# A change to a kernel

A Trainium2 kernel in raw Bass. Each change is traced through the code before it is run; then its result is given, and at the end why.

## The inputs

From the reference program:

~~~python
D_MODEL = 1024
BATCH = 1
SEQ = 512
DEPTH = 2
DEC_BATCH = 8
DEC_SEQ = 8
PAST_LEN = 2048
PAGE_SIZE = 128
HEAD_DIM = 64
N_MIXERS = 4
H_A = D_MODEL // (N_MIXERS * HEAD_DIM)
H_B = D_MODEL // (N_MIXERS * HEAD_DIM)
H_C = D_MODEL // (N_MIXERS * HEAD_DIM)
H_D = D_MODEL // (N_MIXERS * HEAD_DIM)
MIX_WIDTH = (H_A + H_B + H_C + H_D) * HEAD_DIM
DK_B = HEAD_DIM // 2
GLA_RANK = 16
GLA_TAU = 16.0
CHUNK = 64
Q_BLOCK = 128
ROPE_THETA = 500000.0
ROPE_DIMS = HEAD_DIM // 4
DILATIONS = ((128, 1), (512, 4), (2048, 16))
MAX_WINDOW = 2048
SB_BIAS_INIT = -6.0
D_FF = 2 * D_MODEL
EPS = 1e-6
PROJ_SIZES = (
    H_A * HEAD_DIM, H_A * HEAD_DIM, H_A * HEAD_DIM, H_A, H_A, H_A * HEAD_DIM,
    H_B * DK_B, H_B * DK_B, H_B * HEAD_DIM, H_B * HEAD_DIM, GLA_RANK,
    H_C * HEAD_DIM, H_C * HEAD_DIM, H_C * HEAD_DIM,
    H_D * HEAD_DIM, H_D * HEAD_DIM, H_D * HEAD_DIM,
)
N_IN = sum(PROJ_SIZES)
kernel_name = "hybrid_mlstm_gla_dilated_stickbreak_decoder_step"
~~~

The reference program's inputs, by name, type and shape:

~~~text
x_prompt: float32 [1, 512, 1024]
x_sample: float32 [8, 8, 1024]
cache_sb_k: float32 [2, 160, 128, 4, 64]
cache_sb_v: float32 [2, 160, 128, 4, 64]
page_table: int32 [8, 16]
cache_win_k: float32 [2, 8, 2048, 4, 64]
cache_win_v: float32 [2, 8, 2048, 4, 64]
state_mlstm_c: float32 [2, 8, 4, 64, 64]
state_mlstm_n: float32 [2, 8, 4, 64]
state_mlstm_m: float32 [2, 8, 4]
state_gla_s: float32 [2, 8, 4, 32, 64]
g_ffn1_pre: float32 [2, 1024]
w_ffn1_in: float32 [2, 1024, 4096]
w_ffn1_out: float32 [2, 2048, 1024]
g_ffn1_post: float32 [2, 1024]
g_mix_pre: float32 [2, 1024]
w_in: float32 [2, 1024, 3352]
b_ig: float32 [2, 4]
b_fg: float32 [2, 4]
g_head_a: float32 [2, 256]
w_gla_a2: float32 [2, 16, 128]
b_gla_a: float32 [2, 128]
g_head_b: float32 [2, 256]
b_sb: float32 [2, 4]
w_out: float32 [2, 1024, 1024]
g_mix_post: float32 [2, 1024]
g_ffn2_pre: float32 [2, 1024]
w_ffn2_in: float32 [2, 1024, 4096]
w_ffn2_out: float32 [2, 2048, 1024]
g_ffn2_post: float32 [2, 1024]
~~~

## The kernel

This version passes the check below. Parts that the changes do not touch are left out, as marked.

~~~python
from contextlib import ExitStack, contextmanager
import numpy as np
import concourse.bass as bass
from concourse import mybir
ALU = mybir.AluOpType
ACT = mybir.ActivationFunctionType
AX = mybir.AxisListType
F32 = mybir.dt.float32
I32 = mybir.dt.int32
F32R = mybir.dt.float32r
D_MODEL = 1024
SEQ = 512
DEPTH = 2
DEC_BATCH = 8
DEC_SEQ = 8
PAST_LEN = 2048
PAGE = 128
N_PAGES = PAST_LEN // PAGE
N_POOL = DEC_BATCH * N_PAGES * 5 // 4
HD = 64
H = 4
DK_B = HD // 2
RANK = 16
TAU = 16.0
CHUNK = 64
D_FF = 2 * D_MODEL
EPS = 1e-6
ROPE_HALF = HD // 8
THETA = 500000.0
DILATIONS = ((128, 1), (512, 4), (2048, 16))
NEG = -1e30
P = 128
KC = D_MODEL // P
W4 = H * HD
NS = DEC_BATCH * DEC_SEQ
NT = SEQ + NS
PT_TILES = SEQ // P
TILES = PT_TILES + 1
ROWS = [P] * PT_TILES + [NS]
HALF = NT // 2
FF = D_FF // P
SIZES = (W4, W4, W4, H, H, W4, H * DK_B, H * DK_B, W4, W4, RANK, W4, W4, W4, W4, W4, W4)
NAMES = ("aq", "ak", "av", "ai", "af", "ao", "bq", "bk", "bv", "bg", "blr", "cq", "ck", "cv", "dq", "dk", "dv")
COL = {n: sum(SIZES[:i]) for i, n in enumerate(NAMES)}
N_IN = sum(SIZES)
# ... lines 46 to 51 stand in the diff
    return slice(t * P, t * P + ROWS[t])
PARTS = ((slice(0, P), slice(0, PT_TILES)), (slice(0, NS), slice(PT_TILES, TILES)))
def constants():
    f = np.float32
    c = {}
    c["ident"] = np.eye(P, dtype=f)
    p = np.arange(P)
    u = np.arange(SEQ)
    def log_count(delta):
        n = sum(((delta >= 0) & (delta <= w) & (delta % d == 0)).astype(np.int64) for w, d in DILATIONS)
        return np.where(n > 0, np.log(np.maximum(n, 1)), NEG).astype(f)
    c["win_mask"] = log_count(p[:, None] + (SEQ - P) - u[None, :])
    c["strict_mask"] = np.where(p[:, None] > p[None, :], 0, NEG).astype(f)
    c["turned_mask"] = np.where(p[None, :] >= p[:, None], 0, NEG).astype(f)
    c["gla_mask"] = ((p[None, :] >= p[:, None]) & (p[None, :] // CHUNK == p[:, None] // CHUNK)).astype(f)
    s = np.arange(NS)
    same = s[:, None] // DEC_SEQ == s[None, :] // DEC_SEQ
    ok = same & (s[None, :] >= s[:, None])
    c["s_turned_mask"] = np.where(ok, 0, NEG).astype(f)
    c["s_gla_mask"] = ok.astype(f)
# ... lines 72 to 81 stand in the diff
    mine = (g[:, None, None] * SG + rs[None, :, None]) == (s // DEC_SEQ)[None, None, :]
    delta = (rq[:, None] - (s % DEC_SEQ)[None, :])[None]
    c["s_win_new"] = np.where(mine, log_count(delta), NEG).astype(f).transpose(1, 0, 2).copy()
    c["s_sb_new"] = np.where(mine & (delta > 0), 0, NEG).astype(f).transpose(1, 0, 2).copy()
    c["head_cols"] = np.repeat((rh[:, None] == np.arange(H)[None, :]), HD, axis=1).astype(f)
    c["gather_rows"] = ((rs * DEC_SEQ + rq)[:, None] == np.arange(SG * DEC_SEQ)[None, :]).astype(f)
    c["pair_head"] = np.stack([(np.arange(H)[None, :] == 2 * pr + (p // HD)[:, None]) for pr in range(2)],
                              1).astype(f)
    c["bias_rows"] = (np.arange(H)[:, None] == rh[None, :]).astype(f)
    c["head_rows"] = np.repeat(np.eye(H, dtype=f)[:, :, None], P, axis=2)
    first = (np.arange(NT) >= SEQ) & ((np.arange(NT) - SEQ) % DEC_SEQ == 0)
    c["keep_a"] = np.repeat(np.where(first, 0, 1)[None], H, 0).astype(f)
    c["cut_a"] = np.repeat(np.where(first, NEG, 0)[None], H, 0).astype(f)
    start = first | ((np.arange(NT) < SEQ) & (np.arange(NT) % CHUNK == 0))
    c["keep_b"] = np.repeat(np.where(start, 0, 1)[None], P, 0).astype(f)
    q = np.arange(DEC_BATCH // 2)
    req = 2 * q[None, :] + (p // HD)[:, None]
    c["pair_tokens"] = (req[:, :, None] == (s // DEC_SEQ)[None, None, :]).astype(f)
    c["pair_last"] = ((req.T[None] * DEC_SEQ + DEC_SEQ - 1) == s[:, None, None]).astype(f)
    c["token_request"] = ((s // DEC_SEQ)[:, None] == np.arange(DEC_BATCH)[None, :]).astype(f)
    c["request_tokens"] = np.repeat(c["token_request"].T[None], P, 0).copy()
    c["gla_head"] = ((p // DK_B)[:, None] == np.arange(H)[None, :]).astype(f)
    c["gla_cols"] = np.repeat(c["gla_head"], HD, axis=1)
    inv = np.float32(THETA) ** (-np.arange(ROPE_HALF, dtype=f) / np.float32(ROPE_HALF))
    pos = np.concatenate([np.arange(SEQ), PAST_LEN + np.arange(NS) % DEC_SEQ, np.zeros(P - NS)]).astype(f)
    ang = (pos[:, None] * inv[None, :].astype(f)).astype(f)
    for name, fn in (("cos", np.cos), ("sin", np.sin)):
        c[name] = fn(ang).astype(f).reshape(TILES, P, ROPE_HALF).transpose(1, 0, 2).copy()
    return c
RESIDENT = ("ident",)
@contextmanager
def stage(nc, name, sems):
    with ExitStack() as st:
        S = dict(**{s: st.enter_context(nc.semaphore(f"{name}_{s}")) for s in sems.split()})
        st2 = ExitStack()
        def sb(n, shape, dt=F32):
            return st.enter_context(nc.sbuf_tensor(f"{name}_{n}", shape, dt))
        with st2:
            block = st2.enter_context(nc.Block())
# ... lines 121 to 128 left out
def stepper(eng, sem):
    n = [0]
    def step(ins):
        n[0] += 1
        ins.then_inc(sem, 1)
        eng.wait_ge(sem, n[0])
# ... lines 135 to 161 left out
PRE_SEMS = "pre_gain_loaded squares_done rms_done inv_done normed turned h_hi h_lo "
# ... lines 163 to 171 left out
def pre_scalar(act, E, S, B):
    for t, r in enumerate(ROWS):
# ... lines 174 to 184 left out
def pre_vector(dve, E, S, B):
    dve.wait_ge(S["rms_done"], 1)
    dve.reciprocal(B["inv"][:, :], B["rms"][:, :]).then_inc(S["inv_done"], 1)
    dve.wait_ge(S["inv_done"], 1)
# ... lines 189 to 201 left out
def pre_tensor(pe, E, S, B):
    for t, r in enumerate(ROWS):
# ... lines 204 to 216 left out
def post_sync(sp, S, W, w, l, nk, base):
    wv = w[bass.ds(l, 1)].rearrange("o (k p) n -> p (o k) n", p=P)
    for q, (h, k) in enumerate(post_chunks(nk)):
# ... lines 220 to 226 left out
def post_tensor(pe, E, S, W, a_hi, a_lo, nk, base):
    for q, (h, k) in enumerate(post_chunks(nk)):
# ... lines 229 to 231 left out
        for kk in range(4):
            for t, r in enumerate(ROWS):
# ... lines 234 to 254 left out
def post_wait(eng, S, h, t, nk, base):
    if t < TILES - 1:
        eng.wait_ge(S["half_done"], (TILES - 1) * h + t + 1)
    else:
        eng.wait_ge(S["chunk_done"], base + (h + 1) * nk // 4)
def post_scalar(act, E, S, W, y, scratch, rms, nk, base, weight):
# ... lines 261 to 268 left out
    for t, r in enumerate(ROWS):
# ... lines 270 to 276 left out
def post_vector(dve, E, S, W, y, gain, rms, inv, nk, base):
# ... lines 278 to 286 left out
    for t, r in enumerate(ROWS):
# ... lines 288 to 290 left out
    for t, r in enumerate(ROWS):
# ... lines 292 to 390 left out
BLOCKS = (
# ... lines 392 to 404 left out
def project(nc, E, M, l, g_pre, w_in, O):
# ... lines 406 to 408 left out
    with stage(nc, "pr", sems) as (S, sb, block):
# ... lines 410 to 412 left out
        units = []
        for b, (kind, parts) in enumerate(BLOCKS):
            if kind == "turned":
                width = sum(n for _, _, n in parts)
                units += [(b, kind, m, half) for m in range(width // P) for half in range(2)]
                if b == 1:
                    units += [(b, "gates", 0, half) for half in range(2)]
            else:
                units += [(b, kind, t, 0) for t in range(TILES)]
        first_tile = {0: AQ, 1: BQ, 2: DQ}
        numbers = [[n for n, u in enumerate(units) if u[0] == b] for b in range(len(BLOCKS))]
        chunks = 2 * len(BLOCKS)
        @block.sync
        def _(sp):
            sp.dma_start(B["gain"][:], layer_row(g_pre, l)).then_inc(S["pre_gain_loaded"], 16)
            for b, (kind, parts) in enumerate(BLOCKS):
                for hc in range(2):
# ... lines 430 to 434 left out
                    if b == 1:
                        (at, src, width), = parts
                        sp.dma_start(dst[:, :, at:at + width], w_v[:, cs, src:src + width]).then_inc(raw_sem(S, hc), 16)
# ... lines 438 to 441 left out
                    else:
                        if len(parts) == 1:
                            (at, src, width), = parts
                            parts = ((at, src, width // 2), (at + width // 2, src + width // 2, width // 2))
                        for at, src, width in parts:
                            sp.dma_start(dst[:, :, at:at + width], w_v[:, cs, src:src + width]).then_inc(
                                raw_sem(S, hc), 16)
            sp.wait_ge(S["act_out"], (len(units) + 1) // 2)
            sp.wait_ge(S["dve_out"], len(units) // 2)
            n = 0
            for src, pn, sn in ((M["DKV"][:, :, 0:W4], "p_sb_k", "s_sb_k"), (M["DKV"][:, :, W4:], "p_sb_v", "s_sb_v"),
# ... lines 453 to 455 left out
                sp.dma_start(po, src[:, 0:PT_TILES, :]).then_inc(S["stored"], 16)
                sp.dma_start(so, src[:NS, PT_TILES, :]).then_inc(S["stored"], 16)
                n += 2
            sp.wait_ge(S["stored"], 16 * n)
        def raw_count(n):
            return 16 * sum(4 if b == 1 else 2 for b in range(n // 2 + 1))
        @block.tensor
        def _(pe):
            pre_tensor(pe, E, S, B)
            for n in range(chunks):
# ... lines 466 to 468 left out
                for u in numbers[b]:
                    _, kind, m, half = units[u]
# ... lines 471 to 473 left out
                    for c in range(KH):
                        cc = KH * hc + c
                        if kind == "rows":
                            out = E["ps"][:ROWS[m], u % 8, 0:512]
                            ops = (B["hi"][:, cc, tok(m)], B["lo"][:, cc, tok(m)], hi[:, c, :], lo[:, c, :])
                        else:
                            cols = slice(m * P, (m + 1) * P)
                            if kind == "gates":
# ... lines 482 to 488 left out
        def unit_wait(eng, u):
            b = units[u][0]
            if u == numbers[b][-1]:
                eng.wait_ge(S["chunk_done"], 2 * b + 2)
            else:
                eng.wait_ge(S["unit_done"], u + 1 - b)
        def copies(n):
            b, kind, m, half = units[n]
            hs = slice(half * HALF, (half + 1) * HALF)
            bank = E["ps"][:, n % 8, :]
            if kind == "turned":
# ... lines 500 to 502 left out
            if kind == "gates":
# ... lines 504 to 514 left out
        def _(act):
# ... lines 516 to 519 left out
            for n in range(2, chunks + 2):
                if n < chunks:
# ... lines 522 to 524 left out
                if n % 2 == 1:
                    for u in numbers[(n - 2) // 2]:
                        if u % 2 == 0:
                            unit_wait(act, u)
                            for out, src, scale in copies(u):
                                ins = act.activation(out, src, ACT.Copy, scale=scale)
                            ins.then_inc(S["act_out"], 1)
        @block.vector
        def _(dve):
# ... lines 534 to 537 left out
            for n in range(2, chunks + 2):
                if n < chunks:
                    split_vector(dve, S, W, n % 2, n)
                if n % 2 == 1:
                    for u in numbers[(n - 2) // 2]:
                        if u % 2 == 1:
                            unit_wait(dve, u)
                            for out, src, scale in copies(u):
                                if scale == 1.0:
                                    ins = dve.tensor_copy(out, src)
                                else:
                                    ins = dve.tensor_scalar(out, src, scale, None, ALU.mult)
# ... lines 550 to 575 left out
def head_tensor(pe, E, S, h, bank):
    pe.wait_ge(S["head_gated"], len(PARTS))
    for t, r in enumerate(ROWS):
# ... lines 579 to 584 left out
def head_scalar_out(act, E, M, S, chunk, bank):
    for t, r in enumerate(ROWS):
# ... lines 587 to 592 left out
def mlstm(nc, E, M, l, I, O, C):
# ... lines 594 to 598 left out
    with stage(nc, "ml", sems) as (S, sb, block):
# ... lines 600 to 613 left out
        c0 = sb("c0", [P, 4, H, HD + 1])
# ... lines 615 to 642 left out
        np_ = sb("np", [H, HD])
# ... lines 644 to 649 left out
        def _(sp):
# ... lines 651 to 663 left out
            for j in range(2):
                for h in range(H):
                    sp.dma_start(c0[j * HD:(j + 1) * HD, :, h, 0:HD], cv[j, h]).then_inc(S["state"], 16)
# ... lines 667 to 677 left out
            for j in range(2):
                for h in range(H):
                    sp.dma_start(cw[j, h], c0[j * HD:(j + 1) * HD, :, h, 0:HD]).then_inc(S["stored"], 16)
# ... lines 681 to 688 left out
        units = [(h, c) for h in range(H) for c in range(TILES)]
# ... lines 690 to 694 left out
        def _(dve):
# ... lines 696 to 726 left out
            step(dve.tensor_copy(c0[:, :, :, HD], ps[:, 7, 16:32].rearrange("p (q h) -> p q h", q=4)))
# ... lines 728 to 743 left out
            for u, (h, c) in enumerate(units):
# ... lines 745 to 753 left out
            for h in range(H):
                dve.wait_ge(S["out_copied"], H)
                dve.tensor_tensor(c0[:, :, h, :], c0[:, :, h, :],
# ... lines 757 to 759 left out
                dve.tensor_tensor(c0[:, :, h, :], c0[:, :, h, :],
                                  ps[:, h % 2, 0:4 * (HD + 1)].rearrange("p (q e) -> p q e", q=4), ALU.add).then_inc(S["s_state_added"], 1)
            for rs, ts in PARTS:
# ... lines 763 to 767 left out
                for h in range(H):
                    nt = ts.stop - ts.start
                    step(dve.tensor_tensor(hA[rs, ts, h * HD:(h + 1) * HD], oc[rs, h, ts, 0:HD],
                                           den2[rs, ts, h].unsqueeze(2).to_broadcast([rs.stop, nt, HD]), ALU.mult))
            dve.wait_ge(S["gains"], 16)
            dve.wait_ge(S["gate_done"], 2)
            for rs, ts in PARTS:
                nt = ts.stop - ts.start
                step(dve.tensor_tensor(M["AO"][rs, ts, :], M["AO"][rs, ts, :],
                                       gain[rs].unsqueeze(1).to_broadcast([rs.stop, nt, W4]), ALU.mult))
            head_vector(dve, S, HB, hA, M["AO"])
        @block.scalar
        def _(act):
# ... lines 781 to 791 left out
            for u, (h, c) in enumerate(units):
# ... lines 793 to 813 left out
        def _(pe):
            pe.wait_ge(S["exps_done"], 3)
            n = TILES * H
            for k, row in enumerate((wrow, ws, em)):
                for t, r in enumerate(ROWS):
# ... lines 819 to 829 left out
            def scores(u):
                h, c = units[u]
# ... lines 832 to 842 left out
            def outputs(u):
                h, c = units[u]
# ... lines 845 to 854 left out
                else:
# ... lines 856 to 858 left out
                    for q in range(4):
                        mm = pe.matmul(out, qm[:, h, q, :], c0[:, q, h, :], start=False, stop=(q == 3),
# ... lines 861 to 863 left out
            for u in range(len(units) + 1):
                if u < len(units):
# ... lines 866 to 875 left out
            pe.wait_ge(S["weights_done"], len(units))
# ... lines 877 to 888 left out
            pe.transpose(ps[:4 * H, 4, P:2 * P], c0[:, :, :, HD].rearrange("p q h -> p (q h)"), E["ident"][:]).then_inc(S["n_turned"], 1)
            head_tensor(pe, E, S, hA, 2)
def gla(nc, E, M, l, I, O, C):
# ... lines 892 to 896 left out
    with stage(nc, "gl", sems) as (S, sb, block):
# ... lines 898 to 930 left out
        def chunks(x):
# ... lines 932 to 956 left out
        def _(dve):
# ... lines 958 to 972 left out
            for v, mv, rv, size in ((chunks(bsum)[0], chunks(mid)[0], chunks(rest)[0], CHUNK),
                                    (chunks(bsum)[1], chunks(mid)[1], chunks(rest)[1], DEC_SEQ)):
# ... lines 975 to 979 left out
            for n, (dst, x, e) in enumerate(((qi, BQ, y), (qq, BQ, e1), (kk, BK, mid), (kd, BK, rest))):
# ... lines 981 to 992 left out
            for t, r in enumerate(ROWS):
# ... lines 994 to 1024 left out
            for rs, ts in PARTS:
                nt = ts.stop - ts.start
                step(dve.tensor_tensor(M["BVG"][rs, ts, W4:], M["BVG"][rs, ts, W4:],
                                       gain[rs].unsqueeze(1).to_broadcast([rs.stop, nt, W4]), ALU.mult))
# ... lines 1029 to 1031 left out
        def _(act):
# ... lines 1033 to 1047 left out
            for t, r in enumerate(ROWS):
# ... lines 1049 to 1053 left out
        def _(pe):
# ... lines 1055 to 1071 left out
            for t, r in enumerate(ROWS):
# ... lines 1073 to 1112 left out
def rotary(nc, E, M, l, O, C):
    with stage(nc, "ro", "consts dve_step turned_q turned_k act_out dve_out stored rotated") as (S, sb, block):
# ... lines 1115 to 1128 left out
        def _(dve):
            step = stepper(dve, S["dve_step"])
            dve.wait_ge(S["consts"], 32)
            for rs, ts in PARTS:
                for t in range(ts.start, ts.stop):
# ... lines 1134 to 1136 left out
                    for k, (x, f) in enumerate(((x1, cos), (x2, sin), (x1, sin), (x2, cos))):
# ... lines 1138 to 1171 left out
def prompt_attention(nc, E, M, l, kind, qT, kT, v, chunk, I, C):
    sems = ("consts scores_done z_ready maxima negated sums_done inverse act_step dve_step scanned a_ready "
            "turned pt_act pt_dve out_done out_copied")
    window = kind == "window"
    with stage(nc, "pw" if window else "pd", sems) as (S, sb, block):
        ps = E["ps"]
        mask = sb("mask", [P, SEQ if window else P])
# ... lines 1179 to 1185 left out
        n_in = 1 if window else 2
        @block.sync
        def _(sp):
            sp.dma_start(mask[:], C["win_mask" if window else "strict_mask"]).then_inc(S["consts"], 16)
            if not window:
# ... lines 1191 to 1224 left out
        def _(dve):
# ... lines 1226 to 1228 left out
            for i in range(PT_TILES):
# ... lines 1230 to 1233 left out
                if window:
# ... lines 1235 to 1238 left out
                    dve.tensor_scalar(mx[:], mx[:], -1.0, None, ALU.mult).then_inc(S["negated"], 1)
# ... lines 1240 to 1248 left out
                                      ALU.add).then_inc(S["maxima"], 1)
                    dve.wait_ge(S["maxima"], i + 1)
                    dve.wait_ge(S["act_step"], 3 * (i + 1))
                    step(dve.scalar_tensor_tensor(f[:, :, 0:w], z[:, :, 0:w], 0.0, f[:, :, 0:w], ALU.max, ALU.add))
                    for h in range(H):
                        step(dve.tensor_tensor_scan(f[:, h, 0:w][:, ::-1], ones[:, 0:w], f[:, h, 0:w][:, ::-1], 0.0,
                                                    ALU.mult, ALU.add))
                    dve.tensor_tensor(z[:, :, 0:w], z[:, :, 0:w], f[:, :, 0:w], ALU.subtract).then_inc(S["scanned"], 1)
                for h in range(1, H, 2):
                    n = H * i + h
                    dve.wait_ge(S["turned"], n + 1)
                    if n >= 2:
                        dve.wait_ge(S["out_done"], n - 1)
                    dve.tensor_copy(pT[:, 1, 0:w], ps[:, 5, 0:w]).then_inc(S["pt_dve"], 1)
        @block.scalar
        def _(act):
            for i in range(PT_TILES):
                w = (i + 1) * P
                if window:
                    act.wait_ge(S["negated"], i + 1)
                    for h in range(H):
                        act.activation(z[:, h, 0:w], z[:, h, 0:w], ACT.Exp, bias=mx[:, h:h + 1],
                                       accum_out=total[:, h:h + 1]).then_inc(S["sums_done"], 1)
                else:
                    act.wait_ge(S["maxima"], i + 1)
                    act.activation(f[:, :, 0:w], z[:, :, 0:w], ACT.Abs).then_inc(S["act_step"], 1)
                    act.wait_ge(S["act_step"], 3 * i + 1)
                    act.activation(f[:, :, 0:w], f[:, :, 0:w], ACT.Exp, scale=-1.0).then_inc(S["act_step"], 1)
                    act.wait_ge(S["act_step"], 3 * i + 2)
                    act.activation(f[:, :, 0:w], f[:, :, 0:w], ACT.Ln, bias=1.0).then_inc(S["act_step"], 1)
                    act.wait_ge(S["scanned"], i + 1)
                    act.activation(z[:, :, 0:w], z[:, :, 0:w], ACT.Exp).then_inc(S["a_ready"], 1)
                for h in range(0, H, 2):
                    n = H * i + h
                    act.wait_ge(S["turned"], n + 1)
                    if n >= 2:
                        act.wait_ge(S["out_done"], n - 1)
                    act.activation(pT[:, 0, 0:w], ps[:, 4, 0:w], ACT.Copy).then_inc(S["pt_act"], 1)
                for pair in range(2):
# ... lines 1288 to 1294 stand in the diff
    DQT, DKT = M["TR"][:, DQ:DQ + 2, :], M["TR"][:, DK:DK + 2, :]
# ... lines 1296 to 1306 stand in the diff
            chunk0 += len(cks) + 1
    NP_ = len(passes)
    units = [(p, k, j, q["chunks"][k][1]) for p, q in enumerate(passes) for k, j in q["units"]]
    ORDER = []
    for p in range(NP_ + 2):
        if p < NP_:
            ORDER.append(("keys", p))
        if p == 0:
            continue
        if p >= 2:
            ORDER.append(("gather", p - 2))
        if p - 1 < NP_:
            ORDER.append(("values", p - 1))
    def pt_before(p, odd):
        return sum((q["NC"] + 1 + (0 if odd else 1)) // 2 for q in passes[:p])
    sems = ("consts bias_loaded k0 k1 k2 k3 v0 v1 v2 v3 spread q_ready bias_turned bias_ready turned kt_act kt_dve "
            "scores_done z_ready maxed negated abs_done exp_done ln_done f_done sum_done scanned a_ready inv_done "
            "pt_turned pt_act pt_dve out_units out_done rows_ready gathered out_copied ones_ready")
    with stage(nc, "sa", sems) as (S, sb, block):
        ksem, vsem = (S["k0"], S["k1"], S["k2"], S["k3"]), (S["v0"], S["v1"], S["v2"], S["v3"])
        kn = sb("kn", [P, SLOTS, UT, W4])
        vn = sb("vn", [P, SLOTS, UT, W4])
        kt = sb("kt", [P, 2, 2, UT * P])
        z = sb("z", [P, 2, MAXK + NS])
        f = sb("f", [P, MAXK + NS])
        one = sb("one", [P, 1])
        win_mask = sb("win_mask", [P, WIN_TILES * P])
        pT = sb("pT", [P, 2, UT * P])
        new_mask = sb("new_mask", [P, 2, GROUPS, NS])
        head_cols = sb("head_cols", [P, W4])
        gather = sb("gather", [P, SG * DEC_SEQ])
        pair_head = sb("pair_head", [P, 2, H])
        bias_rows = sb("bias_rows", [H, P])
        b = sb("b", [H, 1])
        bcol = sb("bcol", [P, 1])
        qb = sb("qb", [P, NP_, 2, SG, H, DEC_SEQ])
        mx = sb("mx", [P, NP_])
        total = sb("total", [P, NP_])
        rows = sb("rows", [P, W4])
        def load_unit(eng, values, n):
            p, k, j, nt = units[n]
            q = passes[p]
            buf, sem = (vn, vsem[n % SLOTS]) if values else (kn, ksem[n % SLOTS])
            c0, _ = q["chunks"][k]
# ... lines 1351 to 1363 stand in the diff
                _, pages = nc.values_load_multi_w_load_instructions(
                    E["pages"][0:1, at:at + nt], engines=(eng.engine,), min_val=0, max_val=N_POOL - 1,
                    skip_runtime_bounds_check_because="the page table numbers pages of the pool")
# ... lines 1367 to 1374 stand in the diff
                             (gather[:], "gather_rows"), (pair_head[:], "pair_head"), (bias_rows[:], "bias_rows"),
                             (win_mask[:], "s_win_mask")):
                sp.dma_start(dst, C[src]).then_inc(S["consts"], 16)
            sp.dma_start(b[:], layer_col(I["b_sb"], l)).then_inc(S["bias_loaded"], 16)
            nc.disable_value_cache = True
            for n in range(SLOTS):
                load_unit(sp, False, n)
            for n in range(SLOTS):
                load_unit(sp, True, n)
            for what, p in ORDER:
                if what == "gather":
                    continue
                q = passes[p]
                for n in range(q["unit0"], q["unit0"] + len(q["units"])):
                    if n + SLOTS < len(units):
                        sp.wait_ge(S["turned"] if what == "keys" else S["out_units"], n + 1)
                        load_unit(sp, what == "values", n + SLOTS)
            nc.disable_value_cache = False
        @block.tensor
        def _(pe):
            pe.wait_ge(S["consts"], 16 * 7)
            pe.wait_ge(S["bias_loaded"], 16)
            pe.matmul(ps[:, 7, 0:1], bias_rows[:], b[:], start=True, stop=True).then_inc(S["bias_turned"], 1)
            def turn(n):
                arrived(pe, ksem, n)
                if n >= 2:
                    pe.wait_ge(S["kt_act"], n - 1)
                    pe.wait_ge(S["kt_dve"], n - 1)
                for pair in range(2):
                    for i in range(units[n][3]):
                        mm = pe.transpose(ps[:, 2 * (n % 2) + pair, i * P:(i + 1) * P],
                                          kn[:, n % SLOTS, i, pair * P:(pair + 1) * P], E["ident"][:])
                mm.then_inc(S["turned"], 1)
            def scores(n):
                p, k, j, nt = units[n]
                kc = passes[p]["chunk0"] + k
                pe.wait_ge(S["kt_act"], n + 1)
                pe.wait_ge(S["kt_dve"], n + 1)
                if j == 0 and kc >= 2:
                    pe.wait_ge(S["z_ready"], kc - 1)
                for pair in range(2):
                    mm = pe.matmul(ps[32 * j:32 * j + 32, 4 + kc % 2, 0:nt * P],
                                   qb[:, p, pair, j].rearrange("p h q -> p (h q)"), kt[:, n % 2, pair, 0:nt * P],
                                   start=(pair == 0), stop=(pair == 1), tile_position=(0, 32 * j))
                mm.then_inc(S["scores_done"], 1)
            def keys(p):
                q = passes[p]
                first, last = q["unit0"], q["unit0"] + len(q["units"])
# ... lines 1423 to 1429 left out
                kT = M["CKT"] if q["window"] else DKT
# ... lines 1431 to 1437 left out
            def values(p):
                q = passes[p]
                NC = q["NC"]
                pe.wait_ge(S["a_ready"], p + 1)
                def turn_p(k):
                    c0, nt = q["chunks"][k] if k < NC else (q["keys"] // P, 1)
                    if k >= 2:
                        pe.wait_ge(S["pt_act"] if k % 2 == 0 else S["pt_dve"], pt_before(p, k % 2) + (k - 2) // 2 + 1)
                    for i in range(nt):
                        cs = slice((c0 + i) * P, (c0 + i) * P + (P if k < NC else NS))
# ... lines 1448 to 1453 left out
                for k in range(NC):
                    turn_p(k + 1)
                    pe.wait_ge(S["pt_act"] if k % 2 == 0 else S["pt_dve"], pt_before(p, k % 2) + k // 2 + 1)
                    for j in range(SG):
                        n = q["unit0"] + SG * k + j
                        arrived(pe, vsem, n)
                        for i in range(units[n][3]):
                            mm = pe.matmul(ps[32 * j:32 * j + 32, 6, 0:W4],
                                           pT[:, k % 2, i * P + 32 * j:i * P + 32 * j + 32], vn[:, n % SLOTS, i, :],
                                           start=(k == 0 and i == 0), stop=False, skip_group_check=True,
                                           tile_position=(0, 32 * j))
                        mm.then_inc(S["out_units"], 1)
                pe.wait_ge(S["pt_act"] if NC % 2 == 0 else S["pt_dve"], pt_before(p, NC % 2) + NC // 2 + 1)
                v_new = M["CV"][:NS, PT_TILES, :] if q["window"] else M["DKV"][:NS, PT_TILES, W4:]
                pe.matmul(ps[:, 6, 0:W4], pT[:NS, NC % 2, 0:P], v_new, start=False, stop=True,
                          skip_group_check=True).then_inc(S["out_done"], 1)
            def gather_rows(p):
                pe.wait_ge(S["rows_ready"], p + 1)
                if p >= 1:
                    pe.wait_ge(S["out_copied"], p)
                for pair in range(2):
                    mm = pe.matmul(ps[:, 7, pair * 32:pair * 32 + 32], rows[:, pair * P:(pair + 1) * P], gather[:],
                                   start=True, stop=True)
                mm.then_inc(S["gathered"], 1)
            for what, p in ORDER:
                if what == "keys":
                    keys(p)
                elif what == "values":
                    values(p)
                else:
                    gather_rows(p)
        def spread_over(steps, n_units, first):
            at = {}
            for i, s in enumerate(steps):
                at.setdefault(min(first + 2 * i, n_units - 1), []).append(s)
            return at
        @block.scalar
        def _(act):
            act.preload_act_table_set("natural_log_exp_and_others")
# ... lines 1493 to 1501 stand in the diff
                    if s > 1:
                        act.wait_ge(S["scanned"], s - 1)
                    act.activation(fp, zp, ACT.Abs).then_inc(S["abs_done"], 1)
                def exp_():
                    act.wait_ge(S["abs_done"], s)
                    act.activation(fp, fp, ACT.Exp, scale=-1.0).then_inc(S["exp_done"], 1)
                def ln_():
                    act.wait_ge(S["exp_done"], s)
                    act.activation(fp, fp, ACT.Ln, bias=1.0).then_inc(S["ln_done"], 1)
                def last():
                    act.wait_ge(S["scanned"], s)
                    act.activation(zp, zp, ACT.Exp).then_inc(S["a_ready"], 1)
                return [exp_window] if q["window"] else [abs_, exp_, ln_, lambda: None, lambda: None, last]
            def keys(p):
                q = passes[p]
                before = spread_over(weigh(p - 1), len(q["units"]), 1) if p >= 1 else {}
                for x in range(len(q["units"])):
                    n = q["unit0"] + x
                    w = units[n][3] * P
                    act.wait_ge(S["turned"], n + 1)
                    if n >= 2:
                        act.wait_ge(S["scores_done"], n - 1 + sum(r["unit0"] + len(r["units"]) <= n - 2 for r in passes))
                    act.activation(kt[:, n % 2, 0, 0:w], ps[:, 2 * (n % 2), 0:w], ACT.Copy).then_inc(S["kt_act"], 1)
                    for step in before.get(x, ()):
                        step()
            def values(p):
                q = passes[p]
                NC = q["NC"]
                if p == NP_ - 1:
                    for step in weigh(p):
                        step()
                for k in range(0, NC + 1, 2):
                    w, r = (q["chunks"][k][1] * P, P) if k < NC else (P, NS)
                    act.wait_ge(S["pt_turned"], q["chunk0"] + k + 1)
                    if k >= 2:
                        act.wait_ge(S["out_units"], q["unit0"] + SG * (k - 1))
                    elif p >= 1:
                        act.wait_ge(S["out_done"], p)
                    act.activation(pT[:r, 0, 0:w], ps[:r, 0, 0:w], ACT.Copy).then_inc(S["pt_act"], 1)
            for what, p in ORDER:
# ... lines 1542 to 1545 left out
                else:
                    q = passes[p]
                    chunk, at = (4 if q["window"] else 6), SEQ + SG * DEC_SEQ * q["g"]
                    act.wait_ge(S["gathered"], p + 1)
                    act.activation(M["mixT"][:, chunk:chunk + 2, at:at + SG * DEC_SEQ],
                                   ps[:, 7, 0:64].rearrange("p (k t) -> p k t", k=2), ACT.Copy).then_inc(S["out_copied"], 1)
        @block.vector
        def _(dve):
            dve.memset(one[:], 1.0).then_inc(S["ones_ready"], 1)
            dve.wait_ge(S["consts"], 16 * 7)
            for p, q in enumerate(passes):
                qT = M["CQT"] if q["window"] else DQT
                for pair in range(2):
                    qv = qT[:, pair, SEQ + 32 * q["g"]:SEQ + 32 * q["g"] + 32].rearrange("p (s q) -> p s q", q=DEC_SEQ)
                    for h in range(H):
                        ins = dve.tensor_scalar(qb[:, p, pair, :, h, :], qv, pair_head[:, pair, h:h + 1], None, ALU.mult)
                        ins.then_inc(S["q_ready"] if h == H - 1 else S["spread"], 1)
            dve.wait_ge(S["bias_turned"], 1)
            dve.tensor_copy(bcol[:], ps[:, 7, 0:1]).then_inc(S["bias_ready"], 1)
            dve.wait_ge(S["bias_ready"], 1)
            dve.wait_ge(S["ones_ready"], 1)
            dve.wait_ge(S["spread"], 2 * (H - 1) * NP_)
            def take(p, k):
                q = passes[p]
                NC, kc = q["NC"], q["chunk0"] + k
                dve.wait_ge(S["scores_done"], q["unit0"] + p + (SG * (k + 1) if k < NC else SG * NC + 1))
                if p >= 2 and k == 0:
                    dve.wait_ge(S["pt_turned"], passes[p - 2]["chunk0"] + passes[p - 2]["NC"] + 1)
                if k == NC:
                    cs = slice(q["keys"], q["keys"] + NS)
                    mk = new_mask[:, 0 if q["window"] else 1, q["g"], :]
                else:
                    cs = slice(q["chunks"][k][0] * P, (q["chunks"][k][0] + q["chunks"][k][1]) * P)
                    mk = win_mask[:, cs] if q["window"] else None
                src, dst = ps[:, 4 + kc % 2, 0:cs.stop - cs.start], z[:, p % 2, cs]
                if q["window"]:
                    ins = dve.tensor_tensor(dst, src, mk, ALU.add)
                elif k == NC:
                    ins = dve.scalar_tensor_tensor(dst, src, bcol[:, 0:1], mk, ALU.add, ALU.add)
                else:
                    ins = dve.tensor_scalar(dst, src, bcol[:, 0:1], None, ALU.add)
                ins.then_inc(S["z_ready"], 1)
# ... lines 1588 to 1598 stand in the diff
                    dve.scalar_tensor_tensor(fp, zp, 0.0, fp, ALU.max, ALU.add).then_inc(S["f_done"], 1)
                def sums():
                    dve.wait_ge(S["f_done"], s)
                    dve.tensor_tensor_scan(fp[:, ::-1], one[:, 0:1].to_broadcast([P, q["keys"] + NS]), fp[:, ::-1], 0.0,
                                           ALU.mult, ALU.add).then_inc(S["sum_done"], 1)
                    dve.wait_ge(S["sum_done"], s)
                    dve.tensor_tensor(zp, zp, fp, ALU.subtract).then_inc(S["scanned"], 1)
                return [maximum] if q["window"] else [lambda: None, lambda: None, softplus, sums]
            def keys(p):
                q = passes[p]
                before = spread_over(weigh(p - 1), len(q["units"]), 0 if passes[p - 1]["window"] else 3) if p >= 1 else {}
                for x, (k, j) in enumerate(q["units"]):
                    n = q["unit0"] + x
                    w = units[n][3] * P
                    dve.wait_ge(S["turned"], n + 1)
                    if n >= 2:
                        dve.wait_ge(S["scores_done"], n - 1 + sum(r["unit0"] + len(r["units"]) <= n - 2 for r in passes))
                    dve.tensor_copy(kt[:, n % 2, 1, 0:w], ps[:, 2 * (n % 2) + 1, 0:w]).then_inc(S["kt_dve"], 1)
                    if j == 1 and k >= 1:
                        take(p, k - 1)
                    for step in before.get(x, ()):
                        step()
                take(p, q["NC"] - 1)
                take(p, q["NC"])
            def values(p):
                q = passes[p]
                NC = q["NC"]
                if p == NP_ - 1:
                    for step in weigh(p):
                        step()
                for k in range(1, NC + 1, 2):
                    w, r = (q["chunks"][k][1] * P, P) if k < NC else (P, NS)
                    dve.wait_ge(S["pt_turned"], q["chunk0"] + k + 1)
                    if k >= 2:
                        dve.wait_ge(S["out_units"], q["unit0"] + SG * (k - 1))
                    elif p >= 1:
                        dve.wait_ge(S["out_done"], p)
                    dve.tensor_copy(pT[:r, 1, 0:w], ps[:r, 1, 0:w]).then_inc(S["pt_dve"], 1)
                dve.wait_ge(S["out_done"], p + 1)
                if p >= 1:
                    dve.wait_ge(S["gathered"], p)
# ... lines 1640 to 1646 stand in the diff
                    dve.tensor_tensor(rows[:], ps[:, 6, 0:W4], head_cols[:], ALU.mult).then_inc(S["rows_ready"], 1)
            for what, p in ORDER:
                if what == "keys":
                    keys(p)
                elif what == "values":
                    values(p)
def output(nc, E, M, l, I):
    with stage(nc, "ou", POST_SEMS + WEIGHT_SEMS + "mix_hi mix_lo") as (S, sb, block):
        W = weight_buffers(sb)
        hi = sb("mix_hi", [P, KC, NT], F32R)
        lo = sb("mix_lo", [P, KC, NT], F32R)
        gain = sb("gain", [P, D_MODEL])
        rms = sb("rms", [P, TILES])
        inv = sb("inv", [P, TILES])
        y = M["TR"][:].rearrange("p m n -> p (m n)")[:, 0:2 * TILES * 512].rearrange("p (h n) -> p h n", h=2)
        y_scratch = W["raw"][:, 0, 0:D_MODEL]
        @block.sync
        def _(sp):
            sp.dma_start(gain[:], layer_row(I["g_mix_post"], l)).then_inc(S["post_gain_loaded"], 16)
            post_sync(sp, S, W, I["w_out"], l, KC, 0)
        @block.tensor
        def _(pe):
            pe.wait_ge(S["mix_lo"], KC)
            post_tensor(pe, E, S, W, hi, lo, KC, 0)
        @block.scalar
        def _(act):
            split_scalar(act, S, W, 0, 0, 0, False)
            split_scalar(act, S, W, 1, 1, 0, False)
            for c in range(KC):
                act.activation(hi[:, c], M["mixT"][:, c], ACT.Copy).then_inc(S["mix_hi"], 1)
            post_scalar(act, E, S, W, y, y_scratch, rms, KC, 0, 1.0)
        @block.vector
        def _(dve):
            split_vector(dve, S, W, 0, 0)
            split_vector(dve, S, W, 1, 1)
            for c in range(KC):
                dve.wait_ge(S["mix_hi"], c + 1)
                dve.tensor_tensor(lo[:, c], M["mixT"][:, c], hi[:, c].bitcast(F32), ALU.subtract).then_inc(S["mix_lo"], 1)
            post_vector(dve, E, S, W, y, gain, rms, inv, KC, 0)
def mixing(nc, E, l, I, O, C):
    with ExitStack() as ctx:
# ... lines 1688 to 1701 left out
        prompt_attention(nc, E, M, l, "window", M["CQT"], M["CKT"], M["CV"], 4, I, C)
        prompt_attention(nc, E, M, l, "stick", DQT, DKT, M["DKV"][:, :, W4:], 6, I, C)
        sample_attention(nc, E, M, l, I, C)
        output(nc, E, M, l, I)
def program(nc, I, O, C):
    with ExitStack() as ctx:
        def sb(n, shape, dt=F32):
            return ctx.enter_context(nc.sbuf_tensor(n, shape, dt))
        E = dict(
            x=sb("x", [P, TILES, D_MODEL]),
            ident=sb("ident", [P, P]), sumsq=sb("sumsq", [P, TILES]), eps=sb("eps", [P, 2]),
            pages=sb("pages", [1, DEC_BATCH * N_PAGES], I32),
# ... lines 1714 to 1753 left out
def kernel(**inputs):
# ... lines 1755 to 1758 left out
    for name in INPUTS:
        a = np.ascontiguousarray(inputs[name])
        arrays[f"in_{name}"] = a
        I[name] = nc.dram_tensor(f"in_{name}", a.shape, mybir.dt.from_np(a.dtype), kind="ExternalInput").ap()
    for name, a in constants().items():
        arrays[f"const_{name}"] = a
        C[name] = nc.dram_tensor(f"const_{name}", a.shape, F32, kind="ExternalInput").ap()
    for name, shape in OUTPUTS.items():
        O[name] = nc.dram_tensor(f"out_{name}", shape, F32, kind="ExternalOutput").ap()
# ... lines 1768 to 1770 left out
~~~

## The check

Each version is built for the chip and then run in the instruction-level simulator with its race detector on. The run must end, and the outputs must be finite and agree with the reference within bounds. A version can fail by a data race, a semaphore race, a deadlock, NaN or inf, wrong values, a read of memory that it has not written, or a refusal by the build. The simulator fills memory that was never written with NaN and refuses most reads of bytes that still belong to an earlier tile. The race detector takes semaphore waits and drains, with what follows from them, as order. Queue order serves between TensorE's matmuls and transposes, except in the row-tile case below; on another engine it does not order a compute instruction's write after an earlier compute instruction's read, whatever the distance. It also counts as data races, when nothing orders them, two engines on one PSUM bank and 32-partition quadrant, reads included; two matmuls from different row tiles of one tiling mode into one bank and quadrant; and two Pool instructions in which different Q7 cores both read or both write the same 16 partitions, the cores being counted from each operand's start partition. A wait on an engine's compute instruction covers its earlier compute instructions. Most reads of SBUF or PSUM bytes last written under another tensor's name are refused, padding included.

## Change 1, to the kernel above

~~~diff
--- before.py
+++ after.py
@@ -46,6 +46,7 @@
 NEAR = DILATIONS[1][0]
 FAR_TILES = (PAST_LEN - NEAR) // (2 * P)
 WIN_TILES = FAR_TILES + NEAR // P
+UT = 4
 SG = 4
 GROUPS = DEC_BATCH // SG
 def tok(t):
@@ -72,10 +73,13 @@
     rs, rh, rq = p // (H * DEC_SEQ), p // DEC_SEQ % H, p % DEC_SEQ
     row = np.zeros((P, WIN_TILES * P), f)
     for t in range(WIN_TILES):
+        c0 = t // UT * UT
+        nt = min(UT, WIN_TILES - c0)
+        far = max(0, min(FAR_TILES - c0, nt))
         if t < FAR_TILES:
-            pos = t * 2 * P + (np.arange(P) // 8) * 16 + np.arange(P) % 8
+            pos = c0 * 2 * P + p // (8 // far) * 16 + p % (8 // far) * far + (t - c0)
         else:
-            pos = PAST_LEN - NEAR + (t - FAR_TILES) * P + np.arange(P)
+            pos = PAST_LEN - NEAR + (c0 + far - FAR_TILES) * P + p * (nt - far) + (t - c0 - far)
         row[:, t * P:(t + 1) * P] = log_count(PAST_LEN + rq[:, None] - pos[None, :])
     c["s_win_mask"] = row
     g = np.arange(GROUPS)
@@ -1288,7 +1292,6 @@
                     act.wait_ge(S["out_done"], H * i + 2 * pair + 2)
                     act.activation(M["mixT"][:, chunk + pair, i * P:(i + 1) * P], ps[:, 6 + pair, 0:P],
                                    ACT.Copy).then_inc(S["out_copied"], 1)
-UT = 4
 SLOTS = 4
 def sample_attention(nc, E, M, l, I, C):
     ps = E["ps"]
@@ -1296,11 +1299,12 @@
     MAXK = N_PAGES * P
     passes = []
     unit0 = chunk0 = 0
-    for kind in ("window", "stick"):
-        tiles = WIN_TILES if kind == "window" else N_PAGES
-        cks = [(c, min(UT, tiles - c)) for c in range(0, tiles, UT)]
-        for g in range(GROUPS):
+    for g in range(GROUPS):
+        for kind in ("stick", "window"):
+            tiles = WIN_TILES if kind == "window" else N_PAGES
+            cks = [(c, min(UT, tiles - c)) for c in range(0, tiles, UT)]
             passes.append(dict(kind=kind, window=kind == "window", g=g, chunks=cks, unit0=unit0, chunk0=chunk0,
+                               sticks=g + 1,
                                keys=tiles * P, NC=len(cks),
                                units=[(k, j) for k in range(len(cks)) for j in range(SG)]))
             unit0 += SG * len(cks)
@@ -1351,13 +1355,15 @@
             if q["window"]:
                 cache = I["cache_win_v"] if values else I["cache_win_k"]
                 rows_ = cache[bass.ds(l, 1), SG * q["g"] + j].rearrange("o r n d -> (o r) (n d)")
-                for i, t in enumerate(range(c0, c0 + nt)):
-                    if t < FAR_TILES:
-                        src = rows_[t * 2 * P:(t + 1) * 2 * P, :].rearrange("(a b) x -> a b x", b=16)[:, 0:8, :]
-                    else:
-                        r0 = PAST_LEN - NEAR + (t - FAR_TILES) * P
-                        src = rows_[r0:r0 + P, :]
-                    eng.dma_start(buf[:, n % SLOTS, i, :], src).then_inc(sem, 16)
+                far = max(0, min(FAR_TILES - c0, nt))
+                if far:
+                    src = rows_[c0 * 2 * P:(c0 + far) * 2 * P, :].rearrange("(a b i) x -> a b (i x)", b=16 // far, i=far)
+                    eng.dma_start(buf[:, n % SLOTS, 0:far, :].rearrange("p i x -> p (i x)"),
+                                  src[:, 0:8 // far]).then_inc(sem, 16)
+                if far < nt:
+                    r0 = PAST_LEN - NEAR + (c0 + far - FAR_TILES) * P
+                    src = rows_[r0:r0 + (nt - far) * P, :].rearrange("(p i) x -> p (i x)", p=P)
+                    eng.dma_start(buf[:, n % SLOTS, far:nt, :].rearrange("p i x -> p (i x)"), src).then_inc(sem, 16)
             else:
                 cache = I["cache_sb_v"] if values else I["cache_sb_k"]
                 at = (SG * q["g"] + j) * N_PAGES + c0
@@ -1367,8 +1373,14 @@
                 for i, page in enumerate(pages):
                     src = cache[bass.ds(l, 1), bass.ds(page, 1)].rearrange("o q n h d -> (o q n) (h d)")
                     eng.dma_start(buf[:, n % SLOTS, i, :], src).then_inc(sem, 16)
+        def loads(n):
+            p, k, j, nt = units[n]
+            if not passes[p]["window"]:
+                return nt
+            c0, _ = passes[p]["chunks"][k]
+            return int(c0 < FAR_TILES) + int(c0 + nt > FAR_TILES)
         def arrived(eng, sems_, n):
-            eng.wait_ge(sems_[n % SLOTS], 16 * sum(units[x][3] for x in range(n % SLOTS, n + 1, SLOTS)))
+            eng.wait_ge(sems_[n % SLOTS], 16 * sum(loads(x) for x in range(n % SLOTS, n + 1, SLOTS)))
         @block.sync
         def _(sp):
             for dst, src in ((new_mask[:, 0], "s_win_new"), (new_mask[:, 1], "s_sb_new"), (head_cols[:], "head_cols"),
@@ -1493,9 +1505,9 @@
             def weigh(p):
                 q = passes[p]
                 zp, fp = z[:, p % 2, 0:q["keys"] + NS], f[:, 0:q["keys"] + NS]
-                s = p - GROUPS + 1
+                s = q["sticks"]
                 def exp_window():
-                    act.wait_ge(S["negated"], p + 1)
+                    act.wait_ge(S["negated"], q["g"] + 1)
                     act.activation(zp, zp, ACT.Exp, bias=mx[:, p:p + 1], accum_out=total[:, p:p + 1]).then_inc(S["a_ready"], 1)
                 def abs_():
                     act.wait_ge(S["z_ready"], q["chunk0"] + q["NC"] + 1)
@@ -1588,11 +1600,11 @@
             def weigh(p):
                 q = passes[p]
                 zp, fp = z[:, p % 2, 0:q["keys"] + NS], f[:, 0:q["keys"] + NS]
-                s = p - GROUPS + 1
+                s = q["sticks"]
                 def maximum():
                     dve.wait_ge(S["z_ready"], q["chunk0"] + q["NC"] + 1)
                     dve.tensor_reduce(mx[:, p:p + 1], zp, AX.X, ALU.max).then_inc(S["maxed"], 1)
-                    dve.wait_ge(S["maxed"], p + 1)
+                    dve.wait_ge(S["maxed"], q["g"] + 1)
                     dve.tensor_scalar(mx[:, p:p + 1], mx[:, p:p + 1], -1.0, None, ALU.mult).then_inc(S["negated"], 1)
                 def softplus():
                     dve.wait_ge(S["ln_done"], s)
@@ -1640,7 +1652,7 @@
                 if q["window"]:
                     dve.wait_ge(S["a_ready"], p + 1)
                     dve.reciprocal(total[:, p:p + 1], total[:, p:p + 1]).then_inc(S["inv_done"], 1)
-                    dve.wait_ge(S["inv_done"], p + 1)
+                    dve.wait_ge(S["inv_done"], q["g"] + 1)
                     dve.scalar_tensor_tensor(rows[:], ps[:, 6, 0:W4], total[:, p:p + 1], head_cols[:], ALU.mult,
                                              ALU.mult).then_inc(S["rows_ready"], 1)
                 else:
~~~

### Trace

1. The diff, in order.
 - `UT = 4` moves above `constants()`.
 - `s_win_mask` gets new positions, built from `c0`, `nt`, `far`.
 - The pass order becomes g-major, stick before window, with a field `sticks`. This touches `unit0`, `chunk0`, the halves of `z`, and banks 4/5.
 - Window loads shrink to one or two DMAs per unit into `kn`/`vn`, on `k0..k3` and `v0..v3`.
 - `loads(n)` feeds `arrived`.
 - `s` becomes `q["sticks"]` in both `weigh` functions.
 - The waits on `negated`, `maxed` and `inv_done` use `q["g"] + 1`.

2. Constants. NEAR = 512, FAR_TILES = 1536 // 256 = 6, WIN_TILES = 10. The chunks are (0,4), (4,4), (8,2), with far = 4, 2, and max(0, min(-2, 2)) = 0. Is there a division by a zero `far`? `8 // far` runs only for t < 6, where far is 4 or 2. `p` is still `np.arange(P)`, and `UT` is defined at module level above the function.

3. Do the loaded rows match the mask, tile by tile?
 - Chunk 0 has rows 0:1024, b = 4, i = 4, a = 64. `src[:, 0:2]` is [64, 2, 1024]; partition 2a+b, tile i holds row 16a+4b+i. The mask gives `p // 2 * 16 + p % 2 * 4 + t`, the same. For p = 127, t = 3 both give 1008+4+3 = 1015.
 - Chunk 1, far part: rows 1024:1536, b = 8, i = 2, a = 32, slice 0:4, row 1024+16a+2b+i at p = 4a+b. The mask is `1024 + p // 4 * 16 + p % 4 * 2 + (t-4)`. Equal.
 - Chunk 1, near part: r0 = 1536 + 0, rows 1536:1792, row 1536+2p+i. The mask has 1536 + (4+2-6)*128 + 2p + (t-6). Equal.
 - Chunk 2: r0 = 1536+256 = 1792, rows to 2048, row 1792+2p+i. The mask agrees.
 The near rows are covered exactly once. The far rows keep residues 0..7 of every 16, which are those that `delta % 16 == 0` can select for rq in 0..7.

4. Do keys and values keep the same permutation? `turn` puts `kn[:, slot, i]` at columns i*P, which `take` stores at tile c0+i, where `win_mask[:, cs]` is read. `turn_p` turns the same tile c0+i, and it multiplies `vn[:, n % SLOTS, i, :]`. One function, `load_unit`, fills both buffers, so softmax and sum see consistent rows.

5. Operand shapes. The destination `buf[:, n % SLOTS, 0:far, :]` is [128, far, 256] with strides 256 and 1, so `(i x)` merges; it holds 128*1024 elements for chunk 0, as the source does (64*2*1024). In the source `(i x)` also merges, since a cache row is 256 contiguous elements. The partition stays dim 0 on the SBUF side, as the Trainium skill's DMA page demands. A three-dimensional source of [16, 8, 256] against a [128, 256] destination was accepted by the passing code, so the split source is the same kind of pair. Runs are 4 KiB or 2 KiB.

6. DMA counts. `loads` gives chunk 0: 1+0; chunk 1: 1 + int(8 > 6) = 2; chunk 2: 0+1 = 1. Issued DMAs: 1, 2, 1. Stick units issue `nt` = 4 page DMAs and `loads` returns 4. Slot 0 sees units 0, 4, 8, 12 (16 DMAs), then 16, 20, 24 (1+2+1). `arrived(16)` waits 16*17 = 272. Unit 16 is loaded only after `turned` reaches 13, which needs the arrival of unit 12, so no two loads of one slot mix their increments. Values use `out_units` in the same way.

7. Pass table: p0 stick (unit0 0, chunk0 0, NC 4), p1 window (16, 5, 3), p2 stick (28, 9, 4), p3 window (44, 14, 3); 56 units. Are the counters right for a mixed order?
 - `maxed`, `negated` and `inv_done` rise once per window pass: 1 at p1, 2 at p3; waits are g+1 = 1, 2.
 - `abs_done`, `exp_done`, `ln_done`, `f_done`, `sum_done`, `scanned` rise at p0 and p2; `sticks` is 1, 2.
 - `a_ready` rises once per pass, in order, so p+1 holds.
 - `pt_before`: a stick has 3 even and 2 odd turns, (6//2, 5//2); a window has 2 and 2, (5//2, 4//2).
 
8. The `f` buffer: only sticks use it. `abs_` of p2 waits `scanned` ≥ 1, the subtract of p0, its last reader. For `z`, `take(2, 0)` overwrites half 0 after `pt_turned` ≥ 0+4+1 = 5, all turns of p0. `take(3, 0)` waits 5+3+1 = 9, which covers p1. Each pass writes keys+NS columns in full before `weigh` reads them: 2112 or 1344.

9. Score banks: kc runs 0..4, 5..8, 9..13, 14..17. At kc = 5 (bank 5) the wait is `z_ready` ≥ 4, so kc = 3 is read out. At kc = 9 it is ≥ 8, covering kc = 7. The guard for the new-token product is in left-out lines and is unchanged.

10. Can the shorter spread deadlock? A stick's steps now fall in 12 units instead of 16. ScalarE places abs, exp, ln at x = 1, 3, 5, empties at 7 and 9, `last` at min(11, 11). VectorE places empties at 3 and 5, softplus at 7, sums at 9. Softplus at x = 7 needs `ln_done`, which ScalarE reaches at 5; ScalarE's kt copies up to 5 need `turned` of their own unit and scores two units back. VectorE's `take(1, 0)` at x = 5 waits 16+1+4 = 21 scores, which need kt copies up to unit 19, both before the stall point. `last` at 11 needs sums at 9, and sums needs no later ScalarE work. Values of p0 begin after keys(1) on TensorE, so nothing loops back.

11. Window p1 in keys(2): VectorE `maximum` at x = 0 waits `z_ready` ≥ 5+3+1 = 9, met at the end of its own keys(1). ScalarE `exp_window` at x = 1 waits `negated` ≥ 1. For the last pass, a window now, VectorE runs `maximum` in values(3) and ScalarE waits `negated` ≥ 2 there; VectorE's own earlier wait is `z_ready` ≥ 18, already reached. `reciprocal` follows `a_ready` ≥ 4.

12. Bank 6 and `rows`: gather(p-1) precedes values(p) in ORDER and waits `rows_ready` ≥ p, so the bank is read before the next start. `rows` is rewritten after `gathered` ≥ p. The mixT destination uses kind and g: chunk 6 for p0 and p2, chunk 4 for p1 and p3, columns SEQ + 32g. No output position moved.

13. SP stream: after keys(0) and keys(1) loops it has loaded keys to unit 31, then values follow `out_units`. TensorE's keys(1) needs only units to 27. The first loads are now page loads; `E["pages"]` has no wait in this stage either way, its filling being outside the printed lines of `sample_attention`.

14. Weighing. The riskiest new access is the merged window load with its changed row order. It is closed by the matching `pos` lines in the mask and by `loads`, whose 1, 2, 1 equals the DMAs issued. The order-dependent counters were all converted; no printed wait keeps an old window or stick count. The remaining doubt is the builder's handling of the regrouped source and the left-out waits. The forecast is a pass.

Verdict before the run: it passes the check (chance of passing: 90 in 100).

### Result

The version passed the check.

## Why change 1 passed

A near version deadlocked:

~~~text
DeadlockException: Deadlock detected!
simulate(): machine quiescent with 16 timeline(s) still parked — deadlock:
  Core 0: DVE waits for an instruction of its own.
  The program has branches, so an instruction said to be still to come may never run.
  Core 0: DVE is stuck at I-10406 (TensorScalarPtr, kernel.py:1608): sa_maxed (Sem102) is 1 and must be >= 2. DVE I-10404 (TensorReduce, kernel.py:1606) adds 1 on each pass of its loop, and DVE is stuck in that loop at I-10406; 1 more instruction would add to it.
[cut]
~~~

From that version to this one:

~~~diff
--- before.py
+++ after.py
@@ -1508,5 +1508,5 @@
                 s = q["sticks"]
                 def exp_window():
-                    act.wait_ge(S["negated"], p + 1)
+                    act.wait_ge(S["negated"], q["g"] + 1)
                     act.activation(zp, zp, ACT.Exp, bias=mx[:, p:p + 1], accum_out=total[:, p:p + 1]).then_inc(S["a_ready"], 1)
                 def abs_():
@@ -1605,5 +1605,5 @@
                     dve.wait_ge(S["z_ready"], q["chunk0"] + q["NC"] + 1)
                     dve.tensor_reduce(mx[:, p:p + 1], zp, AX.X, ALU.max).then_inc(S["maxed"], 1)
-                    dve.wait_ge(S["maxed"], p + 1)
+                    dve.wait_ge(S["maxed"], q["g"] + 1)
                     dve.tensor_scalar(mx[:, p:p + 1], mx[:, p:p + 1], -1.0, None, ALU.mult).then_inc(S["negated"], 1)
                 def softplus():
@@ -1653,5 +1653,5 @@
                     dve.wait_ge(S["a_ready"], p + 1)
                     dve.reciprocal(total[:, p:p + 1], total[:, p:p + 1]).then_inc(S["inv_done"], 1)
-                    dve.wait_ge(S["inv_done"], p + 1)
+                    dve.wait_ge(S["inv_done"], q["g"] + 1)
                     dve.scalar_tensor_tensor(rows[:], ps[:, 6, 0:W4], total[:, p:p + 1], head_cols[:], ALU.mult,
                                              ALU.mult).then_inc(S["rows_ready"], 1)
~~~

The place most easily broken is the set of counters that rise once per window pass. With `for g in range(GROUPS): for kind in ("stick", "window")`, the windows are passes 1 and 3. `maxed`, `negated` and `inv_done` therefore reach only 1 and then 2. The deciding rule comes from the code: a wait must ask for no more increments than can arrive while its engine is parked there; for an engine's wait on its own increments, those are the ones ahead of it on its queue. `q["g"] + 1` asks for 1 and 2. The old `p + 1` fitted the former order, in which the windows were passes 0 and 1.

The near version kept `p + 1`. In pass 1 the single `tensor_reduce` (I-10404) brings `sa_maxed` to 1. DVE then parks at I-10406 on `must be >= 2`, and the one further increment lies behind it on its own queue. The near version's waits on `negated` and `inv_done` ask for 2 in pass 1 as well; its run stopped before showing them separately.

The stick side has the same shape and is closed by `s = q["sticks"]`, giving 1 and 2. `a_ready` rises in every pass, so its `p + 1` stays right.

The merged loads also agree with the mask, and `loads` counts 1, 2 and 1 DMAs for the three window chunks, as issued.

On a chip. No chip run of this version is shown, and a pass in the simulator leaves that open.

The trace in hindsight. The forecast was right. Step 7 decided it: it lists `maxed`, `negated` and `inv_done` as rising once per window pass, with waits of 1 and 2, which is exactly what the near version lacked. Steps 3 and 6 close the other real risk, row order and DMA counts. 

Step 5 rested partly on what the passing code had been accepted with. Steps 9 and 13 touched left-out or unprinted lines: the new-token product's guard and the filling of `E["pages"]`. The pass settles, for the simulator, step 14's doubts about the builder's handling of the regrouped source and about the left-out waits.

To carry over. When passes of different kinds are reordered or interleaved, recount every semaphore that only one kind increments, and check that each wait uses that kind's own ordinal rather than the global pass number.
